# Layer-0 input normalisation: scaled activations produced before the squares, a wider square buffer, and a later place for the sum of squares on the tensor engine

A Trainium2 kernel in raw Bass, reviewed for correctness before it was run.

## The reference

~~~python
import math
import jax, jax.numpy as jnp
from jax import lax
import numpy as np
D_MODEL = 1024
BATCH = 1
SEQ = 512
DEPTH = 2
N_META = 16
C_CONV = D_MODEL
CONV_K = 31
HEAD_DIM = 64
N_HEADS = D_MODEL // (2 * HEAD_DIM)
V_DIM = 2 * HEAD_DIM
Q_W = N_HEADS * 2 * HEAD_DIM
K_W = N_HEADS * 2 * HEAD_DIM
V_W = N_HEADS * V_DIM
GATE_W = 2 * D_MODEL
N_IN = 2 * C_CONV + Q_W + K_W + V_W + GATE_W
SPLITS = (2 * C_CONV, 2 * C_CONV + Q_W, 2 * C_CONV + Q_W + K_W, 2 * C_CONV + Q_W + K_W + V_W)
D_FF = 4 * D_MODEL
ROPE_THETA = 10000.0
BLOCK_Q = 128
NORM_EPS = 1e-6
SUBLN_EPS = 1e-5
kernel_name = 'hybrid_conformer_conv_diff_attn_gated'
def rms_norm(t, g, eps=NORM_EPS):
    t32 = t.astype(jnp.float32)
    y = t32 * lax.rsqrt(jnp.mean(t32 * t32, axis=-1, keepdims=True) + eps)
    return (y * g.astype(jnp.float32)).astype(t.dtype)
def layer_norm(t, g, b, eps=NORM_EPS):
    t32 = t.astype(jnp.float32)
    mu = jnp.mean(t32, axis=-1, keepdims=True)
    var = jnp.mean(jnp.square(t32 - mu), axis=-1, keepdims=True)
    y = (t32 - mu) * lax.rsqrt(var + eps)
    return (y * g.astype(jnp.float32) + b.astype(jnp.float32)).astype(t.dtype)
def rope_tables(n_pos, dim):
    inv = 1.0 / (ROPE_THETA ** (jnp.arange(0, dim, 2, dtype=jnp.float32) / dim))
    ang = jnp.arange(n_pos, dtype=jnp.float32)[:, None] * inv[None, :]
    return jnp.cos(ang), jnp.sin(ang)
def apply_rope(t, cos, sin):
    c = cos[None, :, None, None, :]
    s = sin[None, :, None, None, :]
    t32 = t.astype(jnp.float32)
    t1, t2 = jnp.split(t32, 2, axis=-1)
    return jnp.concatenate([t1 * c - t2 * s, t2 * c + t1 * s], axis=-1).astype(t.dtype)
def causal_depthwise_conv(a, w, b):
    y = lax.conv_general_dilated(a, w.reshape(CONV_K, 1, C_CONV).astype(a.dtype), window_strides=(1,),
                                 padding=[(CONV_K - 1, 0)], dimension_numbers=('NWC', 'WIO', 'NWC'),
                                 feature_group_count=C_CONV)
    return y + b
def diff_attention(q, k, v, lam):
    L = q.shape[1]
    scale = HEAD_DIM ** -0.5
    outs = []
    for i in range(L // BLOCK_Q):
        kend = (i + 1) * BLOCK_Q
        qs = q[:, i * BLOCK_Q:kend]
        ks = k[:, :kend]
        vs = v[:, :kend]
        s = jnp.einsum('bqhcd,bkhcd->bchqk', qs, ks).astype(jnp.float32) * scale
        q_pos = i * BLOCK_Q + jnp.arange(BLOCK_Q)
        k_pos = jnp.arange(kend)
        mask = k_pos[None, :] <= q_pos[:, None]
        s = jnp.where(mask, s, -jnp.inf)
        p = jax.nn.softmax(s, axis=-1)
        a = p[:, 0] - lam * p[:, 1]
        outs.append(jnp.einsum('bhqk,bkhe->bqhe', a.astype(vs.dtype), vs))
    return jnp.concatenate(outs, axis=1)
def setup_inputs(seed: int = 0) -> dict:
    key = jax.random.key(seed)
    ks = jax.random.split(key, 20)
    f32 = jnp.float32
    nrm = lambda k, shape, s: jax.random.normal(k, shape, f32) * s
    return {
        'x': nrm(ks[0], (BATCH, SEQ, D_MODEL), 1.0),
        'meta_tokens': nrm(ks[1], (N_META, D_MODEL), 1.0),
        'norm_mix': 1.0 + nrm(ks[2], (DEPTH, D_MODEL), 0.02),
        'w_in': nrm(ks[3], (DEPTH, D_MODEL, N_IN), D_MODEL ** -0.5),
        'b_glu': nrm(ks[4], (DEPTH, 2 * C_CONV), 0.02),
        'conv_w': nrm(ks[5], (DEPTH, CONV_K, C_CONV), CONV_K ** -0.5),
        'conv_b': nrm(ks[6], (DEPTH, C_CONV), 0.02),
        'conv_ln_g': 1.0 + nrm(ks[7], (DEPTH, C_CONV), 0.02),
        'conv_ln_b': nrm(ks[8], (DEPTH, C_CONV), 0.02),
        'w_pw': nrm(ks[9], (DEPTH, C_CONV, D_MODEL), C_CONV ** -0.5),
        'b_pw': nrm(ks[10], (DEPTH, D_MODEL), 0.02),
        'q_norm': 1.0 + nrm(ks[11], (DEPTH, HEAD_DIM), 0.02),
        'k_norm': 1.0 + nrm(ks[12], (DEPTH, HEAD_DIM), 0.02),
        'lambdas': nrm(ks[13], (DEPTH, 4, HEAD_DIM), 0.1),
        'subln': 1.0 + nrm(ks[14], (DEPTH, V_DIM), 0.02),
        'w_o': nrm(ks[15], (DEPTH, D_MODEL, D_MODEL), D_MODEL ** -0.5),
        'norm_mlp': 1.0 + nrm(ks[16], (DEPTH, D_MODEL), 0.02),
        'w_up': nrm(ks[17], (DEPTH, D_MODEL, D_FF), D_MODEL ** -0.5),
        'w_down': nrm(ks[18], (DEPTH, D_FF, D_MODEL), 0.5 * D_FF ** -0.5),
    }
def reference(x, meta_tokens, norm_mix, w_in, b_glu, conv_w, conv_b, conv_ln_g, conv_ln_b, w_pw, b_pw,
              q_norm, k_norm, lambdas, subln, w_o, norm_mlp, w_up, w_down):
    B, S, D = x.shape
    L = S + N_META
    Lp = -(-L // BLOCK_Q) * BLOCK_Q
    meta = jnp.broadcast_to(meta_tokens[None].astype(x.dtype), (B, N_META, D))
    h = jnp.concatenate([meta, x, jnp.zeros((B, Lp - L, D), x.dtype)], axis=1)
    cos, sin = rope_tables(Lp, HEAD_DIM)
    for l in range(DEPTH):
        lam_init = 0.8 - 0.6 * math.exp(-0.3 * l)
        u = rms_norm(h, norm_mix[l])
        proj = u @ w_in[l]
        glu_in, q, k, v, gates = jnp.split(proj, SPLITS, axis=-1)
        a = glu_in + b_glu[l]
        a = a[..., :C_CONV] * jax.nn.sigmoid(a[..., C_CONV:])
        a = causal_depthwise_conv(a, conv_w[l], conv_b[l])
        a = jax.nn.silu(layer_norm(a, conv_ln_g[l], conv_ln_b[l]))
        y_conv = a @ w_pw[l] + b_pw[l]
        q = apply_rope(rms_norm(q.reshape(B, Lp, N_HEADS, 2, HEAD_DIM), q_norm[l]), cos, sin)
        k = apply_rope(rms_norm(k.reshape(B, Lp, N_HEADS, 2, HEAD_DIM), k_norm[l]), cos, sin)
        v = v.reshape(B, Lp, N_HEADS, V_DIM)
        lp = lambdas[l].astype(jnp.float32)
        lam = jnp.exp(jnp.sum(lp[0] * lp[1])) - jnp.exp(jnp.sum(lp[2] * lp[3])) + lam_init
        o = diff_attention(q, k, v, lam)
        o = rms_norm(o, subln[l], SUBLN_EPS) * (1.0 - lam_init)
        y_attn = o.reshape(B, Lp, D)
        g_conv, g_attn = jnp.split(gates, 2, axis=-1)
        merged = jax.nn.sigmoid(g_conv) * y_conv + jax.nn.sigmoid(g_attn) * y_attn
        h = h + merged @ w_o[l]
        u = rms_norm(h, norm_mlp[l])
        h = h + jnp.square(jax.nn.relu(u @ w_up[l])) @ w_down[l]
    return h[:, N_META:N_META + S]
_drawn_inputs = setup_inputs
def setup_inputs(seed=0):
    import zlib
    import numpy as np
    out = dict(_drawn_inputs(seed))
    spreads = {}
    factors = {'norm_mix': 2.897,
     'b_glu': 5.955,
     'conv_b': 3.32,
     'conv_ln_g': 5.775,
     'conv_ln_b': 6.531,
     'b_pw': 3.861,
     'q_norm': 5.998,
     'k_norm': 7.381,
     'subln': 5.524,
     'norm_mlp': 3.897}
    for name, (base, spread) in spreads.items():
        noise = np.random.default_rng([zlib.crc32(name.encode()), seed]).standard_normal(out[name].shape)
        drawn = base * np.exp(spread * noise) if base else spread * noise
        out[name] = __import__('jax').numpy.asarray(drawn.astype(out[name].dtype))
    for name, factor in factors.items():
        out[name] = (out[name] * factor).astype(out[name].dtype)
    return out
~~~

## The kernel before

This version passed the check below.

Parts that the change does not touch are left out, as marked.

~~~python
import math
from contextlib import ExitStack
import numpy as np
import concourse.bass as bass
from concourse import mybir
ACT = mybir.ActivationFunctionType
ALU = mybir.AluOpType
AX_X = mybir.AxisListType.X
F32 = mybir.dt.float32
F32R = mybir.dt.float32r
BF16 = mybir.dt.bfloat16
I32 = mybir.dt.int32
ds = bass.ds
P = 128
LAYERS = 2
D = 1024
NT = D // P
SEQ = 512
META = 16
T = META + SEQ
TAPS = 31
PAD = TAPS - 1
HEADS = 8
HD = 64
NORM_EPS = 1e-6
SUBLN_EPS = 1e-5
SCALE = HD ** -0.5
MASKED = -1e30
ROPE_THETA = 10000.0
TOK = [(0, META)] + [(META + P * i, P) for i in range(SEQ // P)]
NTOK = len(TOK)
SLAB = NT * 2 * P
N_GLU, N_QKV, N_GATE, N_PW, N_O, N_MLP = 8, 12, 8, 4, 4, 32
S_QKV = N_GLU
S_GATE = S_QKV + N_QKV
S_PW = S_GATE + N_GATE
S_O = S_PW + N_PW
S_MLP = S_O + N_O
SLABS = S_MLP + N_MLP
MLP_ORDER = [("up", 0), ("up", 1), ("down", 0), ("up", 2), ("down", 1), ("up", 3), ("down", 2), ("down", 3)]
A_GLU, A_GATE, A_PW, A_O, A_MLP = 0, 16, 32, 40, 48
A_TILES = A_MLP + 64
V_NMIX, V_NMLP, V_BA, V_BG, V_CB, V_LNG, V_LNB, V_BPW, V_SUB, V_CW = 0, 8, 16, 24, 32, 40, 48, 56, 64, 65
V_N = V_CW + NT * TAPS
R_COS, R_SIN, R_QN, R_KN, R_LAM = 0, NTOK * HD, 2 * NTOK * HD, 2 * NTOK * HD + HD, 2 * NTOK * HD + 2 * HD
R_N = R_LAM + 4 * HD
WIDTH = [META + P * i for i in range(NTOK)]
E_OFF = [1344, 1200, 928, 528, 0]
E_N = 1360
S_AT = {4: 0, 3: 0, 2: 0, 1: 272, 0: 432, "tail": 416}
FRONT = 512
GROUPS = [[2, 1, 0, "tail"], [4], [3]]
EARLY = 11
EARLY_TILES = 6
LATE = [(ch + j, k) for ch in range(0, NT, 2) for k in range(EARLY if ch < EARLY_TILES else 0, TAPS) for j in range(2)]
HEAD_TAPS = range(PAD - META + 1, TAPS)
BLOCK = {(4, 1): 0, (4, 2): 1, (4, 3): 2, (4, 4): 3, (3, 1): 4, (3, 2): 5, (3, 3): 6, (1, 1): 7,
         (2, 1): 8, (2, 2): 9, (0, 0): 10, (1, 0): 11, (2, 0): 12, (3, 0): 13, (4, 0): 14}
ROUNDS = [[(4, 1), (4, 2), (4, 3), (4, 4)], [(3, 1), (3, 2), (3, 3), (1, 1)], [(2, 1), (2, 2), (0, 0)],
          [(1, 0), (2, 0), (3, 0), (4, 0)]]
class Count:
    def __init__(self, eng, sem):
        self.eng, self.sem, self.n, self.off = eng, sem, 0, None
    def value(self, back=0):
        return self.n - back if self.off is None else self.off + (self.n - back)
    def mark(self, ins):
        ins.then_inc(self.sem, 1)
        self.n += 1
    def link(self, ins, back=0):
        self.mark(ins)
        if self.off is not None or self.n > back:
# ... lines 72 to 74 left out
    def leave(self, turns):
        assert self.n - self.start == self.per, (self.n - self.start, self.per)
        self.n, self.off = self.start + turns * self.per, None
def announce(eng, ins, sem, value):
    ins.then_inc(sem, 1)
    eng.wait_ge(sem, value)
def turns(eng, n, body, chain=None, per=0, peel=False):
    if peel:
        body(0)
# ... lines 84 to 101 left out
EARLY_GATES = 8
def schedule(layer, stage):
# ... lines 104 to 116 left out
    if stage:
        after = {-1: pv, 3: y, 4: [("q", pair)], 7: [("k", pair, 0)], 9: s(h0, 0), 10: e(h0, 0), 13: s(h0, 1), 14: e(h0, 1),
                 16: s(h0, 2) + [("k", pair, 1)] + e(h0, 2), 19: s(h1, 0) + [("t", h0, 0)], 20: [("t", h0, 1)] + e(h1, 0), 21: [("pv", h0)] + s(h1, 1) + e(h1, 1),
                 24: s(h1, 2) + e(h1, 2), 25: [("y", h0)], 27: [("t", h1, 0)], 28: [("t", h1, 1)]}
    steps, n = list(after.get(-1, [])), len(b_tiles(layer))
    after = {k if k < 18 else k - 2 * (3 * NTOK - n): what for k, what in after.items()}
    for j in range(n):
        if after.get(2 * j):
            steps += [("tile", j, 0)] + after[2 * j] + [("tile", j, 1)]
        else:
            steps.append(("tile", j, None))
        steps += after.get(2 * j + 1, [])
    return steps
# ... lines 130 to 144 left out
                    order += [("y", layer, x)] + ([("y0", layer, x)] if meta else [])
    return {name: n for n, name in enumerate(order)}
ROUND = transpose_rounds()
def build(nc, x_t, w_slabs, pvecs, rows_in, ident_in, mask_in, identb_in, out, h_spill):
    ctx = ExitStack()
    with ctx:
        sem = lambda name: ctx.enter_context(nc.semaphore(name))
        base = -(-nc.sbuf_base // 64) * 64
        def region(size):
            nonlocal base
            at, base = base, base + -(-size // 32) * 32
            return at
        def at(name, shape, dt, offset):
            return nc.alloc_sbuf_tensor_at(name, shape, dt, offset=offset)
        ROW = T * 4
        r_a, r_u, r_x, r_o = region(NT * ROW), region(2 * NT * ROW), region(NT * (T + PAD) * 4), region(NT * ROW)
        r_p, r_w = region(4 * NT * ROW + 288), region(6 * SLAB * 4)
        h = at("h", [P, NT, T], F32, r_a)
        conv = at("conv", [P, NT, T], F32, r_a)
        u = at("u", [P, 2, NT, T], F32R, r_u)
        xg = at("xg", [P, NT, T + PAD], F32, r_x)
        down_tmp = at("down_tmp", [P, T], F32, r_x)
        sumsq = at("sumsq", [P, T], F32, r_x + ROW)
        sq = at("sq", [P, 2, T], F32, r_x + 2 * ROW)
        o_t = at("o_t", [P, NT, T], F32, r_o)
        glu_g = at("glu_g", [P, 2, T], F32, r_o)
        glu_s = at("glu_s", [P, 2, T], F32, r_o + 2 * ROW)
        glu_a = at("glu_a", [P, 2, T], F32, r_o + 4 * ROW)
        rows = at("rows", [P, R_N], F32, r_o + 6 * ROW)
        tap = at("tap", [P, NT, META], F32, r_o + 6 * ROW)
        relu = at("relu", [P, 2, T], F32, r_o)
        relu2 = at("relu2", [P, T], F32, r_o + 2 * ROW)
        c = r_p
        tabs = at("tabs", [P, 2, 2, NTOK, HD], F32, c); c += 4 * NTOK * HD * 4
        rtmp = at("rtmp", [P, NTOK, 2 * P], F32, c); c += NTOK * 2 * P * 4
        raw = at("raw", [P, 2, NTOK, 2 * P], F32, c); c += 2 * NTOK * 2 * P * 4
        assert EARLY_GATES * ROW <= c - r_p
        qk = at("qk", [P, 2, 2, 2, T], F32R, c); c += 8 * ROW
        v_sb = at("v_sb", [P, 2, NTOK, 2 * P], F32, c); c += 2 * NTOK * 2 * P * 4
        e = at("e", [P, 2, E_N], F32, c); c += 2 * E_N * 4
        a_t = at("a_t", [P, 15, P], F32, c); c += 15 * P * 4
        es_eps = at("es_eps", [P, 2, 8], F32, c); c += 2 * 8 * 4
        squares = at("squares", [P, 4, HD], F32, c); c += 4 * HD * 4
        s_tail = at("s_tail", [P, 2, T - FRONT], F32, c); c += 2 * (T - FRONT) * 4
        nw_a, nw_v, nw_y = (at(x, [P, 2 * 4 * NTOK], F32, c + 160 * k) for k, x in enumerate(["nw_a", "nw_v", "nw_y"])); c += 480
        assert c <= r_w
        sg = at("sg", [P, 2 * NT, T], F32, r_p)
        cact = at("cact", [P, 2, NT, T], F32R, r_p + 2 * NT * ROW)
        ln_mean, ln_rs, ln_t = (at(x, [P, T], F32, r_x + k * ROW) for k, x in enumerate(["ln_mean", "ln_rs", "ln_t"]))
        ln_sq = at("ln_sq", [P, 4, T], F32, r_x + 4 * ROW)
        g_tmp = at("g_tmp", [P, 2, T], F32, r_x + 4 * ROW)
        m_tmp = at("m_tmp", [P, 2, T], F32, r_x + 6 * ROW)
        u2 = at("u2", [P, 2, NT, T], F32R, r_p)
        hid_b = at("hid_b", [P, 2, NT, T], F32R, r_p + 2 * NT * ROW)
# ... lines 199 to 207 left out
        r_inv2 = small("r_inv2", [P, T])
        pvec = small("pvec", [P, V_N])
        ident = small("ident", [P, P])
        ones = small("ones", [P, P])
# ... lines 212 to 220 left out
        q_scale = small("q_scale", [P, NTOK, 4])
        mx = small("mx", [P, 2, 6])
        nb = small("nb", [P, 2, 6])
        es = small("es", [P, 2, 6])
        er = small("er", [P, 2, 6])
        osq = small("osq", [P, 6])
        assert base <= nc.sbuf_usable_end, (base, nc.sbuf_usable_end)
        psum = ctx.enter_context(nc.psum_tensor("psum", [P, 8, 512], F32))
        S_BANK, T_BANK, CONV_BANK = 2, 4, (6, 7)
        ST_BANK = (6, 7)
        SUM_BANK, SUM_COL = 6, 304
        in_landed = sem("in_landed")
        h_landed = [sem(f"h_landed{k}") for k in range(4)]
        pv_landed, rows_landed = sem("pv_landed"), sem("rows_landed")
        w_landed = [sem("w_landed0"), sem("w_landed1")]
        spilled, reloaded, stored = sem("spilled"), sem("reloaded"), sem("stored")
        w_ready, w_used = sem("w_ready"), sem("w_used")
        w_high = sem("w_high")
        a_full, b_full, s_full, t_full = (sem(x) for x in ("a_full", "b_full", "s_full", "t_full"))
        st_full = sem("st_full")
        a_free, b_free, t_free = ([sem(f"{x}{k}") for k in range(2)] for x in ("a_free", "b_free", "t_free"))
        const_ready = sem("const_ready")
        h_new = sem("h_new")
        u_hi, u_ready = sem("u_hi"), sem("u_ready")
        ms_ready, sqrt_ready = sem("ms_ready"), sem("sqrt_ready")
        ln_ready = sem("ln_ready")
        glu_sig, glu_out = sem("glu_sig"), sem("glu_out")
        conv_head, centred, squared, sq_used = (sem(x) for x in ("conv_head", "centred", "squared", "sq_used"))
        var_ready, dev_ready = sem("var_ready"), sem("dev_ready")
        silu_in, silu_hi, cact_ready = sem("silu_in"), sem("silu_hi"), sem("cact_ready")
        roped, raw_clear, turned = sem("roped"), sem("raw_clear"), sem("turned")
        qk_hi = sem("qk_hi")
        max_ready, exp_done, p_ready = sem("max_ready"), sem("exp_done"), sem("p_ready")
        o_sq = sem("o_sq")
        lam_in, lam_exp = sem("lam_in"), sem("lam_exp")
        gate_out = sem("gate_out")
        m_in, m_hi, m_ready = sem("m_in"), sem("m_hi"), sem("m_ready")
        hid_hi, hid_ready = sem("hid_hi"), sem("hid_ready")
        v_chain, a_chain, p_chain = sem("v_chain"), sem("a_chain"), sem("p_chain")
        block = ctx.enter_context(nc.Block())
        def mid4(ap, n):
            return ap.rearrange("p t (o d) -> p t o d", o=1).to_broadcast([P, ap.shape[1], n, ap.shape[2]])
        def a_ps(layer, slot, full=False):
            lo, n, k = (0, T, 2) if full else span(layer)
            return psum[:, 2 * slot:2 * slot + k, 0:n // k]
        def row(ap, layer, full=False):
            lo, n, k = (0, T, 2) if full else span(layer)
            return ap[:, lo:lo + n].rearrange("p (a b) -> p a b", a=k)
        def rown(ap, i, layer, full=False):
            lo, n, k = (0, T, 2) if full else span(layer)
            return ap[:, ds(i, 1), lo:lo + n].rearrange("p o (a b) -> p (o a) b", a=k)
        def a_wait(eng, layer, slab, tile, k, col):
# ... lines 273 to 287 left out
        def last_pv(layer, hh):
            return ("pv", layer, hh - 1) if hh else ("pv", layer - 1, HEADS - 1)
        def st_ps(layer, full=False):
            lo, n, k = (0, T, 2) if full else span(layer)
            if full:
                return psum[:, SUM_BANK:SUM_BANK + k, 0:n // k]
            return psum[:, ST_BANK[0]:ST_BANK[k - 1] + 1:ST_BANK[1] - ST_BANK[0], 0:n // k]
# ... lines 295 to 417 left out
        def _(pe):
            def a_tile(layer, slot, b, col, src, full=False, waits=None, blocks=range(NT)):
                lo, n, k = (0, T, 2) if full else span(layer)
                n //= k
# ... lines 422 to 430 left out
                return last
            def a_slabs(layer, slab, tile, n_turns, src, ready, full=False, hooks=()):
                s0, n0 = layer * SLABS + slab, layer * A_TILES + tile
                def body(i, hooks=()):
                    hooks = list(hooks)
                    for b in range(2):
# ... lines 437 to 447 left out
                if n_turns > 1:
                    with pe.Fori(int(bool(hooks)), n_turns) as i:
                        body(i)
            def partition_sums(layer, ready, value, src, full=False, cols=False):
                lo, n, k = (0, T, 2) if full else span(layer)
                n //= k
# ... lines 454 to 459 left out
                last.then_inc(st_full, 1)
            def channel_sums(layer, ready, value, srcs, done, begins=True, ends=True):
                lo, n, k = span(layer)
                n //= k
# ... lines 464 to 517 left out
            def values(layer, hh):
# ... lines 519 to 528 left out
                if 0 in q_tiles(layer):
                    bank = t_round(("o0", layer, hh))
                    nc.tensor.matmul(psum[0:META, bank, 0:P], a_t[0:META, BLOCK[0, 0], 0:META], v_sb[0:META, hh // 2 % 2, 0, cut],
                                     start=True, stop=True).then_inc(t_full, 1)
            def y_transposes(layer, hh):
                pv_read_wait(pe, layer, hh)
# ... lines 535 to 541 left out
            def qk_transposes(layer, pair, name, head):
                x = "qk".index(name)
                pe.wait_ge(roped, (layer * 4 + pair) * 2 + x + 1)
                if head == 0:
# ... lines 546 to 548 left out
                            last = nc.tensor.transpose(psum[:, bank, (2 * y_ + hh) * META:(2 * y_ + hh + 1) * META],
                                                       raw[0:META, y_, 0, hh * P:hh * P + P], ident[0:META, 0:META])
                    last.then_inc(t_full, 1)
                for hh in range(2) if head is None else [head]:
                    bank = t_round((name, layer, pair, hh))
                    for t in range(1, NTOK):
                        last = nc.tensor.transpose(psum[:, bank, (t - 1) * P:t * P], raw[:, x, t, hh * P:hh * P + P], ident[:])
                    last.then_inc(t_full, 1)
            def early_gate(layer, k, part):
                slab, n = layer * SLABS + S_GATE + k // 2, layer * A_TILES + A_GATE + k
                if part == 0:
                    if k % 2 == 0:
                        pe.wait_ge(w_ready, slab + 1)
                    if k:
                        pe.wait_ge(a_free[(k - 1) % 2], (n - 1) // 2 + 1)
                    else:
                        b_read_wait(pe, b_before(layer, 4))
                last = a_tile(layer, 0, slab % 2, k % 2, u, blocks=range(part * NT // 4, (part + 1) * NT // 4))
                if part == 3:
                    last.then_inc(w_used if k % 2 else a_full, 1)
            pe.wait_ge(const_ready, 1)
            pe.wait_ge(in_landed, 48)
            for layer in range(LAYERS):
                a_slabs(layer, 0, A_GLU, N_GLU // 2, u, (u_ready, layer * 2 * NT), full=True,
                        hooks=[lambda: partition_sums(layer, u_ready, (layer * 2 + 1) * NT, sumsq, full=True, cols=True)])
                pe.wait_ge(a_free[0], layer * A_TILES // 2 + NT)
                for stage in range(5):
                    tiles, n = b_tiles(layer), b_before(layer, stage)
                    for step, x, *c in schedule(layer, stage):
                        if step == "tile":
                            what, t = tiles[x]
                            slab = layer * SLABS + S_QKV + 3 * stage + "vqk".index(what)
                            pe.wait_ge(w_ready, slab + 1)
                            b_tile(layer, n + x, slab % 2, t, c[0])
                        elif step == "gate":
                            early_gate(layer, x, c[0])
                        elif step in ("q", "k"):
                            qk_transposes(layer, x, step, c[0] if c else None)
                        elif step == "s":
                            if (x, *c) == (0, 0):
                                pe.wait_ge(a_free[1], layer * A_TILES // 2 + NT)
                            scores(layer, x, c[0])
                        elif step == "t":
                            transposes(layer, x, c[0])
                        elif step == "pv":
                            values(layer, x)
                        elif step == "y":
                            y_transposes(layer, x)
                pe.wait_ge(exp_done, (layer + 1) * HEADS * 2 * 3)
# ... lines 598 to 602 left out
                def squares_summed():
                    for i in range(NT):
                        pe.wait_ge(squared, layer * NT + i + 1)
                        channel_sums(layer, None, 0, [ln_sq[:, i % 4, :]], st_full if i == NT - 1 else sq_used, begins=i == 0, ends=i == NT - 1)
                a_slabs(layer, S_GATE + 4, A_GATE + 8, 1, u, None, hooks=[squares_summed, last_y])
                a_slabs(layer, S_GATE + 6, A_GATE + 12, 1, u, None)
                a_slabs(layer, S_PW, A_PW, 2, cact, (cact_ready, layer * NT))
                a_slabs(layer, S_O, A_O, 2, u, (m_ready, layer * NT))
                for k, (what, g) in enumerate(MLP_ORDER):
                    if what == "up":
                        a_slabs(layer, S_MLP + 4 * k, A_MLP + 8 * k, 2, u2, (u_ready, (layer * 2 + 1) * NT))
                        if g == 0:
                            partition_sums(layer, u_ready, (layer * 2 + 2) * NT, sumsq)
                    else:
                        a_slabs(layer, S_MLP + 4 * k, A_MLP + 8 * k, 2, hid[g % 2], (hid_ready, (layer * 4 + g) * NT))
        @block.scalar
        def _(act):
            chain = Count(act, a_chain)
            link = chain.link
            def norm_tile(i, k, par, layer, gain, dst, full=False):
                if not (isinstance(k, int) and k < 2):
                    act.wait_ge(u_ready, k - 1)
                lo, n, _ = (0, T, 2) if full else span(layer)
                nc.scalar.activation(sq[:, par, lo:lo + n],
                                     h[:, ds(i, 1), lo:lo + n].rearrange("p o n -> p (o n)"), ACT.Square)
                nc.scalar.mul(dst[:, 0, ds(i, 1), lo:lo + n].rearrange("p o n -> p (o n)"),
                              h[:, ds(i, 1), lo:lo + n].rearrange("p o n -> p (o n)"), pvec[:, ds(gain + i, 1)]).then_inc(u_hi, 1)
            def b_evict(layer, pair, j, what, t):
                n = b_before(layer, pair) + j
# ... lines 632 to 637 left out
                if what == "v":
                    if t == 0 and (layer or pair > 1):
                        before = ("pv", layer, 2 * pair - 3) if pair > 1 else ("pv", layer - 1, HEADS - 1)
                        act.wait_ge(t_full, ROUND[before] + 1)
                        if pair > 1 and 0 in q_tiles(layer):
                            act.wait_ge(t_full, ROUND["o0", layer, 2 * pair - 3] + 1)
                    nc.scalar.mul(v_sb[0:tn, pair % 2, t, :], psum[0:tn, n % 2, 0:2 * P], rs_t[0:tn, t:t + 1]).then_inc(b_free[n % 2], 1)
                else:
                    x = "qk".index(what)
# ... lines 647 to 661 left out
            def exps(layer, hh, n):
# ... lines 663 to 667 left out
                for c in range(2):
# ... lines 669 to 672 left out
                    for i in GROUPS[n]:
                        if i in q_tiles(layer):
                            tn, w = TOK[i][1], min(WIDTH[i], FRONT)
                            ins = nc.scalar.activation(e[0:tn, c, E_OFF[i]:E_OFF[i] + w], psum[0:tn, banks[c], S_AT[i]:S_AT[i] + w], ACT.Exp,
                                                       bias=nb[0:tn, c, i:i + 1], scale=q_scale[0:tn, i, x:x + 1], accum_out=es[0:tn, c, i:i + 1])
                    ins.then_inc(exp_done, 1)
            def at_evict(layer, hh, half):
                g = layer * HEADS + hh
# ... lines 681 to 693 left out
            def o_squares(layer, hh):
# ... lines 695 to 700 left out
                if 0 in q_tiles(layer):
                    n = ROUND["o0", layer, hh]
                    act.wait_ge(t_full, n + 1)
                    link(nc.scalar.activation(y[0:META, 0, :], psum[0:META, T_BANK + n % 2, 0:P], ACT.Square, accum_out=osq[0:META, 0:1]))
                    nc.scalar.copy(y[0:META, 0, :], psum[0:META, T_BANK + n % 2, 0:P]).then_inc(t_free[n % 2], 1)
                for i in range(1, NTOK):
                    last = nc.scalar.activation(y[:, i, :], psum[:, T_BANK + pv % 2, (i - 1) * P:i * P], ACT.Square, accum_out=osq[:, i:i + 1])
                last.then_inc(o_sq, 1)
            def y_evict(layer, hh):
# ... lines 710 to 712 left out
                act.wait_ge(t_full, n + 1)
                nc.scalar.mul(o_t[:, hh, META:T], psum[:, T_BANK + n % 2, :], sub_g[:, 0:1]).then_inc(t_free[n % 2], 1)
                if 0 in q_tiles(layer):
                    n = ROUND["y0", layer, hh]
                    act.wait_ge(t_full, n + 1)
                    nc.scalar.mul(o_t[:, hh, 0:META], psum[:, T_BANK + n % 2, 0:META], sub_g[:, 0:1]).then_inc(t_free[n % 2], 1)
            def qk_evict(layer, pair, name, head):
                x = "qk".index(name)
                if head == 0:
                    n = ROUND["meta", layer, pair]
                    act.wait_ge(t_full, n + 1)
                    x0 = 0 if 0 in q_tiles(layer) else 1
                    nc.scalar.copy(qk[:, x0:2, :, 0, 0:META], psum[:, T_BANK + n % 2, 2 * x0 * META:4 * META].rearrange("p (x h m) -> p x h m", x=2 - x0, h=2)).then_inc(qk_hi, 1)
                for hh in range(2) if head is None else [head]:
                    n = ROUND[name, layer, pair, hh]
                    act.wait_ge(t_full, n + 1)
                    nc.scalar.copy(qk[:, x, hh, 0, META:T], psum[:, T_BANK + n % 2, :]).then_inc(qk_hi, 1)
            act.wait_ge(const_ready, 1)
            for layer in range(LAYERS):
                lo, n, k = span(layer)
                if layer == 0:
                    act.dma_start(pvec[:], pvecs[layer]).then_inc(pv_landed, 16)
                    act.wait_ge(pv_landed, 16)
                    for i in range(NT):
                        act.wait_ge(h_landed[i // 2], 16)
                        norm_tile(i, i, i % 2, 0, V_NMIX, u, full=True)
                if layer == 0:
                    act.dma_start(rows[:], rows_in[layer]).then_inc(rows_landed, 16)
                act.wait_ge(ms_ready, layer + 1)
                nc.scalar.activation(r_inv[:], r_inv2[:], ACT.Sqrt).then_inc(sqrt_ready, 1)
                with act.Fori(0, NT // 2) as i:
                    for j in range(2):
                        act.wait_ge(a_free[0], a_read(layer, A_GLU, i * 2 + j))
                        nc.scalar.activation(glu_s[:, j, :], glu_g[:, j, :], ACT.Sigmoid, bias=pvec[:, ds(i * 2 + (V_BG + j), 1)]).then_inc(glu_sig, 1)
                act.wait_ge(lam_in, layer + 1)
                nc.scalar.activation(lam[:, 0:2], lam[:, 0:2], ACT.Exp).then_inc(lam_exp, 1)
                for stage in range(5):
                    for step, x, *c in schedule(layer, stage):
                        if step == "tile" and c[0] != 0:
                            b_evict(layer, stage, x, *b_tiles(layer)[x])
                        elif step in ("q", "k"):
                            qk_evict(layer, x, step, c[0] if c else None)
                        elif step == "e":
                            exps(layer, x, c[0])
                        elif step == "t":
                            at_evict(layer, x, c[0])
                        elif step == "pv":
                            o_squares(layer, x)
                        elif step == "y":
                            y_evict(layer, x)
# ... lines 763 to 767 left out
                for i in range(NT):
                    act.wait_ge(centred, layer * NT + i + 1)
                    if i >= 4:
                        act.wait_ge(sq_used, layer * (NT - 1) + i - 3)
                    nc.scalar.activation(ln_sq[:, i % 4, lo:lo + n], conv[:, i, lo:lo + n], ACT.Square).then_inc(squared, 1)
                gate_sigmoid(EARLY_GATES - 1, EARLY_GATES)
                act.wait_ge(var_ready, layer + 1)
# ... lines 775 to 777 left out
                for i in range(NT):
                    act.wait_ge(silu_in, layer * NT + i + 1)
                    link(nc.scalar.activation(conv[:, i, lo:lo + n], conv[:, i, lo:lo + n], ACT.Silu,
                                              bias=pvec[:, V_LNB + i:V_LNB + i + 1], scale=pvec[:, V_LNG + i:V_LNG + i + 1]))
                    nc.scalar.copy(cact[:, 0, i, lo:lo + n], conv[:, i, lo:lo + n]).then_inc(silu_hi, 1)
                gate_sigmoid(EARLY_GATES + 2, 2 * NT)
# ... lines 784 to 794 left out
                for kk, (what, g) in enumerate(MLP_ORDER):
                    if what == "up":
                        r0 = (layer * 4 + g) * NT
                        def body(i):
                            for j in range(2):
# ... lines 800 to 804 left out
                                nc.scalar.activation(hid[g % 2][:, 0, ds(i * 2 + j, 1), lo:lo + n].rearrange("p o n -> p (o n)"),
                                                     relu[:, j, lo:lo + n], ACT.Square).then_inc(hid_hi, 1)
                        turns(act, NT // 2, body, peel=not r0)
                    elif g == 3 and layer + 1 < LAYERS:
                        act.wait_ge(u_ready, (layer * 2 + 2) * NT)
                        act.dma_start(pvec[:], pvecs[layer + 1]).then_inc(pv_landed, 16)
                        act.dma_start(rows[:], rows_in[layer + 1]).then_inc(rows_landed, 16)
                        act.wait_ge(pv_landed, 16 * (layer + 2))
# ... lines 813 to 819 left out
        def _(dve):
            chain = Count(dve, v_chain)
            link = chain.link
            V = nc.vector
            def norm_tile(i, k, par, layer, gain, dst, full=False):
                lo, n, _ = (0, T, 2) if full else span(layer)
                dve.wait_ge(u_hi, k + 1)
                link(V.tensor_tensor(sumsq[:, lo:lo + n], sumsq[:, lo:lo + n], sq[:, par, lo:lo + n], ALU.add))
                announce(dve, V.scalar_tensor_tensor(out=dst[:, 1, ds(i, 1), lo:lo + n], in0=h[:, ds(i, 1), lo:lo + n],
# ... lines 829 to 843 left out
            def rope_stats(layer, pair):
                G = 4 * NTOK
# ... lines 846 to 871 left out
            def silu_lo(layer, i):
                lo, n, _ = span(layer)
                dve.wait_ge(silu_hi, layer * NT + i + 1)
                V.tensor_tensor(cact[:, 1, i, lo:lo + n], conv[:, i, lo:lo + n], cact[:, 0, i, lo:lo + n], ALU.subtract).then_inc(cact_ready, 1)
            def maxima(layer, hh, n):
                step = (layer * HEADS + hh) * 3 + n
# ... lines 878 to 908 left out
            def subln_stats(layer, hh):
                g = layer * HEADS + hh
                dve.wait_ge(o_sq, g + 1)
                link(V.scalar_tensor_tensor(out=nw_v[:, 0:NTOK], in0=osq[:, 0:NTOK], scalar=1.0 / P, in1=es_eps[:, hh % 2, 0:NTOK], op0=ALU.mult, op1=ALU.add))
                rsqrt(NTOK)
            def subln(layer, hh, stats=True):
                pv = ROUND["pv", layer, hh]
                if stats:
                    subln_stats(layer, hh)
                for i in q_tiles(layer):
# ... lines 919 to 921 left out
                    else:
                        n = ROUND["o0", layer, hh]
                        dve.wait_ge(t_free[n % 2], n // 2 + 1)
                        src = y[0:META, 0, :]
                    ins = V.tensor_scalar(y[0:tn, i, :], src, nw_y[0:tn, i:i + 1], None, ALU.mult)
                    if i == 0:
                        chain.mark(ins)
                    elif i == NTOK - 1:
                        announce(dve, ins, t_free[pv % 2], pv // 2 + 1)
                    else:
                        chain.mark(ins)
                dve.wait_ge(v_chain, chain.value())
            def qk_evict(layer, pair, name, head=None):
                x = "qk".index(name)
                hi = (layer * 4 + pair) * 5 + 2 * x
                hi += name == "k"
                if head == 0:
                    n = ROUND["meta", layer, pair]
                    dve.wait_ge(qk_hi, hi)
                    for y_ in range(0 if 0 in q_tiles(layer) else 1, 2):
                        ins = V.tensor_tensor(qk[:, y_, :, 1, 0:META], psum[:, T_BANK + n % 2, 2 * y_ * META:(2 * y_ + 2) * META].rearrange("p (h m) -> p h m", h=2),
                                              qk[:, y_, :, 0, 0:META], ALU.subtract)
                    ins.then_inc(t_free[n % 2], 1)
                for hh in range(2) if head is None else [head]:
                    n = ROUND[name, layer, pair, hh]
                    dve.wait_ge(qk_hi, hi + hh + 1)
                    V.tensor_tensor(qk[:, x, hh, 1, META:T], psum[:, T_BANK + n % 2, :], qk[:, x, hh, 0, META:T], ALU.subtract).then_inc(t_free[n % 2], 1)
            def gate(layer, k):
                a_wait(dve, layer, S_GATE, A_GATE, k // 2, k % 2)
                slot = 0 if k < EARLY_GATES else k % 2
                V.tensor_tensor(row(sg[:, k, :], layer), a_ps(layer, slot), row(r_inv[:], layer), ALU.mult).then_inc(a_free[k % 2], 1)
            V.memset(ones[:], 1.0).then_inc(const_ready, 1)
            for buf in (es, mx, osq, ms_t, ssq):
                link(V.memset(buf[:], 1.0))
            for layer in range(LAYERS):
                lo, n, k = span(layer)
                lam_init = 0.8 - 0.6 * math.exp(-0.3 * layer)
                dve.wait_ge(pv_landed, 16 * (layer + 1))
                if layer == 0:
                    link(V.memset(sumsq[:], 0.0))
                    for i in range(NT):
                        dve.wait_ge(h_landed[i // 2], 16)
                        norm_tile(i, i, i % 2, 0, V_NMIX, u, full=True)
                dve.wait_ge(st_full, layer * 4 + 1)
                announce(dve, V.tensor_scalar(row(r_inv2[:], layer, True), st_ps(layer, True), 1.0 / D, NORM_EPS, ALU.mult, ALU.add), ms_ready, layer + 1)
                dve.wait_ge(sqrt_ready, layer + 1)
                link(V.reciprocal(r_inv[:], r_inv[:]))
                newton(r_inv[:], r_inv2[:], glu_a[:, 1, :])
                link(V.memset(xg[:, :, 0:PAD], 0.0))
                def glu_body(i):
                    early = []
                    if not isinstance(i, int):
                        early = [(ch, k) for k in range(EARLY) for ch in range(2)]
                    def some_early(m):
                        for _ in range(m):
                            if early:
                                ch, k = early.pop(0)
                                link(conv_tap(layer, i * 2 - 2, ch, k, False, k == EARLY - 1), back=1)
                    for j in range(2):
                        k = i * 2 + j
                        a_wait(dve, layer, 0, A_GLU, k, 0)
                        V.tensor_tensor(row(glu_g[:, j, :], layer, True), a_ps(layer, 2 if isinstance(i, int) and j else 0, True), row(r_inv[:], layer, True), ALU.mult).then_inc(a_free[0], 1)
                        some_early(5)
                        a_wait(dve, layer, 0, A_GLU, k, 1)
                        announce(dve, V.tensor_tensor(row(glu_a[:, j, :], layer, True), a_ps(layer, 1, True), row(r_inv[:], layer, True), ALU.mult), a_free[1], a_read(layer, A_GLU, k))
                        dve.wait_ge(glu_sig, k + (layer * NT + 1))
                        announce(dve, V.scalar_tensor_tensor(out=xg[:, ds(k, 1), PAD:PAD + T], in0=glu_a[:, j:j + 1, :], scalar=pvec[:, ds(k + V_BA, 1)],
                                                      in1=glu_s[:, j:j + 1, :], op0=ALU.add, op1=ALU.mult), glu_out, k + (layer * NT + 1))
                        some_early(6)
                glu_body(0)
                for t, (t0, tn) in enumerate(TOK):
                    link(V.tensor_scalar(ms_t[0:tn, t:t + 1], psum[0:tn, SUM_BANK, SUM_COL + 2 * t:SUM_COL + 2 * t + 1], 1.0 / D, NORM_EPS, ALU.mult, ALU.add))
                link(V.tensor_scalar(eps_t[:], ms_t[:], NORM_EPS, None, ALU.mult))
                link(V.tensor_copy(nw_v[:, 0:8], ms_t[:]))
                rsqrt(8)
# ... lines 997 to 999 left out
                link(V.tensor_tensor(lp[:, :, 0, :], lp[:, :, 0, :], lp[:, :, 1, :], ALU.mult))
                announce(dve, V.tensor_reduce(lam[:, 0:2], lp[:, :, 0, :], AX_X, ALU.add), lam_in, layer + 1)
                link(V.tensor_scalar(sub_g[:], pvec[:, V_SUB:V_SUB + 1], 1.0 - lam_init, None, ALU.mult))
                if layer:
                    dve.wait_ge(spilled, 16 * NT * layer)
# ... lines 1005 to 1008 left out
                dve.wait_ge(lam_exp, layer + 1)
                link(V.tensor_tensor(lam[:, 2:3], lam[:, 1:2], lam[:, 0:1], ALU.subtract))
                link(V.tensor_scalar(lam[:, 3:4], lam[:, 2:3], -lam_init, None, ALU.add))
                H2 = HD // 2
                for x, gain in enumerate((R_QN, R_KN)):
# ... lines 1014 to 1171 left out
def kernel(**inputs):
# ... lines 1173 to 1207 left out
    rep = lambda v: np.tile(v.reshape(1, -1), (P, 1))
# ... lines 1209 to 1213 left out
    for name, a in [("x_t", x_t), ("w_slabs", w_slabs), ("pvecs", pvecs), ("rows", rows), ("ident", ident), ("mask", mask), ("identb", ident.astype(ml_dtypes.bfloat16))]:
        arrays[name] = np.ascontiguousarray(a)
        args.append(nc.dram_tensor(name, arrays[name].shape, mybir.dt.from_np(arrays[name].dtype), kind="ExternalInput").ap())
    out = nc.dram_tensor("out", (P, NT, SEQ), F32, kind="ExternalOutput").ap()
    spill = nc.dram_tensor("h_spill", (P, NT, T), F32, kind="Internal").ap()
# ... lines 1219 to 1222 left out
~~~

## The change

The change shortens the path to the first GLU matmul of layer 0. The scalar engine first produces all eight gain-scaled high parts of `u`, and the vector engine follows with the low parts, so the tensor engine's inputs no longer queue behind the squares. The squares then go into eight separate slots of the still idle `xg` region. They are summed in place, with tile 0's square as the seed instead of a memset, and the tensor engine takes the partition sums one hook later under their own semaphore.

~~~diff
--- before.py
+++ after.py
@@ -165,8 +165,10 @@
         xg = at("xg", [P, NT, T + PAD], F32, r_x)
         down_tmp = at("down_tmp", [P, T], F32, r_x)
         sumsq = at("sumsq", [P, T], F32, r_x + ROW)
         sq = at("sq", [P, 2, T], F32, r_x + 2 * ROW)
+        sq_all = at("sq_all", [P, NT, T], F32, r_x)
+        SQ_AT = [1, 0] + list(range(2, NT))
         o_t = at("o_t", [P, NT, T], F32, r_o)
         glu_g = at("glu_g", [P, 2, T], F32, r_o)
         glu_s = at("glu_s", [P, 2, T], F32, r_o + 2 * ROW)
         glu_a = at("glu_a", [P, 2, T], F32, r_o + 4 * ROW)
@@ -241,8 +243,9 @@
         a_free, b_free, t_free = ([sem(f"{x}{k}") for k in range(2)] for x in ("a_free", "b_free", "t_free"))
         const_ready = sem("const_ready")
         h_new = sem("h_new")
         u_hi, u_ready = sem("u_hi"), sem("u_ready")
+        x_sq, x_summed = sem("x_sq"), sem("x_summed")
         ms_ready, sqrt_ready = sem("ms_ready"), sem("sqrt_ready")
         ln_ready = sem("ln_ready")
         glu_sig, glu_out = sem("glu_sig"), sem("glu_out")
         conv_head, centred, squared, sq_used = (sem(x) for x in ("conv_head", "centred", "squared", "sq_used"))
@@ -569,9 +572,10 @@
             pe.wait_ge(const_ready, 1)
             pe.wait_ge(in_landed, 48)
             for layer in range(LAYERS):
                 a_slabs(layer, 0, A_GLU, N_GLU // 2, u, (u_ready, layer * 2 * NT), full=True,
-                        hooks=[lambda: partition_sums(layer, u_ready, (layer * 2 + 1) * NT, sumsq, full=True, cols=True)])
+                        hooks=[lambda: partition_sums(layer, u_ready, (layer * 2 + 1) * NT, sumsq, full=True, cols=True)] if layer else
+                        [lambda: None, lambda: partition_sums(layer, x_summed, 1, sumsq, full=True, cols=True)])
                 pe.wait_ge(a_free[0], layer * A_TILES // 2 + NT)
                 for stage in range(5):
                     tiles, n = b_tiles(layer), b_before(layer, stage)
                     for step, x, *c in schedule(layer, stage):
@@ -734,9 +738,11 @@
                     act.dma_start(pvec[:], pvecs[layer]).then_inc(pv_landed, 16)
                     act.wait_ge(pv_landed, 16)
                     for i in range(NT):
                         act.wait_ge(h_landed[i // 2], 16)
-                        norm_tile(i, i, i % 2, 0, V_NMIX, u, full=True)
+                        nc.scalar.mul(u[:, 0, i, :], h[:, i, :], pvec[:, V_NMIX + i:V_NMIX + i + 1]).then_inc(u_hi, 1)
+                    for i in range(NT):
+                        nc.scalar.activation(sq_all[:, SQ_AT[i], :], h[:, i, :], ACT.Square).then_inc(x_sq, 1)
                 if layer == 0:
                     act.dma_start(rows[:], rows_in[layer]).then_inc(rows_landed, 16)
                 act.wait_ge(ms_ready, layer + 1)
                 nc.scalar.activation(r_inv[:], r_inv2[:], ACT.Sqrt).then_inc(sqrt_ready, 1)
@@ -957,12 +963,20 @@
                 lo, n, k = span(layer)
                 lam_init = 0.8 - 0.6 * math.exp(-0.3 * layer)
                 dve.wait_ge(pv_landed, 16 * (layer + 1))
                 if layer == 0:
-                    link(V.memset(sumsq[:], 0.0))
                     for i in range(NT):
                         dve.wait_ge(h_landed[i // 2], 16)
-                        norm_tile(i, i, i % 2, 0, V_NMIX, u, full=True)
+                        dve.wait_ge(u_hi, i + 1)
+                        V.scalar_tensor_tensor(out=u[:, 1, i, :], in0=h[:, i, :], scalar=pvec[:, V_NMIX + i:V_NMIX + i + 1], in1=u[:, 0, i, :],
+                                               op0=ALU.mult, op1=ALU.subtract).then_inc(u_ready, 1)
+                    for i in range(1, NT):
+                        dve.wait_ge(x_sq, i + 1)
+                        ins = V.tensor_tensor(sumsq[:], sumsq[:], sq_all[:, SQ_AT[i], :], ALU.add)
+                        if i < NT - 1:
+                            link(ins)
+                        else:
+                            announce(dve, ins, x_summed, 1)
                 dve.wait_ge(st_full, layer * 4 + 1)
                 announce(dve, V.tensor_scalar(row(r_inv2[:], layer, True), st_ps(layer, True), 1.0 / D, NORM_EPS, ALU.mult, ALU.add), ms_ready, layer + 1)
                 dve.wait_ge(sqrt_ready, layer + 1)
                 link(V.reciprocal(r_inv[:], r_inv[:]))
~~~

## The check

The check is the build for the chip, then a run in the instruction-level simulator with its race detector on. The run must end, and the outputs must be finite and agree with the reference within bounds. The ways it can end:

A. it passes
B. a data race: two accesses to the same memory (SBUF, PSUM or DRAM) that nothing orders, a PSUM bank conflict among them
C. a semaphore race: a wait that different increments can meet, or an increment or clear that is not ordered with a wait and can change what the wait sees
D. deadlock or hang: instructions wait on each other for ever, whether the build finds the cycle, the simulator stops, or the run times out
E. NaN or inf turns up in an output or on the way
F. wrong values: finite, but they differ from the reference by more than the check allows
G. a read of memory that was never written or still holds another tile's data, or an access out of bounds
H. the build refuses the kernel: no space, an operand or instruction that the hardware rules do not allow, or a check of the builder such as low-precision accumulation
I. the chip stops the program with an error

## The review, before the run

**Layout of the square buffer.** `sq_all` starts at `r_x` with a row of `T*4 = ROW = 2112` bytes, and `sumsq` is at `r_x + ROW`, so it is slot 1. `SQ_AT = [1, 0, 2, ..., 7]` sends tile 0's square into `sumsq`. Tile 1 goes to slot 0 and the others to their own slots, so no addend aliases the accumulator. The 16896 bytes fit in the 17856 bytes of `xg`. Tile 0's Square writes all 528 columns, so dropping the memset leaves no unwritten byte. The order of addition is unchanged.

**ACT to DVE.** ACT increments `x_sq` once per square, eight in all. The first add handles i=1 and waits for 2, so both the seed and its addend have landed. The last add waits for 8. The first six adds go through `link`, which waits on the add itself, and the seventh waits through `announce(dve, ins, x_summed, 1)`. The read-modify-write of `sumsq` is therefore ordered.

**DVE to PE and reuse of `r_x`.** PE reads `sumsq` after `x_summed >= 1`, which has a single increment. DVE next writes this region in `V.memset(xg[:, :, 0:PAD], 0.0)`. That follows `dve.wait_ge(st_full, layer * 4 + 1)`, which the last sum matmul raises. The other aliases (`ln_*`, `g_tmp`, `m_tmp`, `down_tmp`, `sq`) belong to later stages.

**`h` against `conv`.** These share `r_a`, and ACT now reads `h` later than before. The early conv taps on DVE come after its wait for `x_sq >= 8`. Any engine that follows `glu_out` is also behind that wait. No layer-0 write into `h` that could arrive earlier is visible.

**`u_hi` and `u_ready`.** Both still gain exactly 8 in the layer-0 input normalisation, so the later bases such as `(layer * 2 + 1) * NT` hold. DVE waits `u_hi >= i + 1` before reading the high part. The increment on the low part then carries both halves to PE. Dropping the self-wait is harmless: the following adds touch none of `u`, and later rewrites of `u` come after PE has consumed it. `pvec` and `h` are covered by `pv_landed` and `h_landed` on both engines.

**Shapes and dtypes.** `u[:, 0, i, :]`, `h[:, i, :]` and the one-column `pvec` slices match the old operands with a static index. Two more semaphores stay below the 256 on the core, of which some are reserved.

**Least trusted place: the hook position.** The list `[lambda: None, lambda: partition_sums(layer, x_summed, 1, ...)]` moves the sums one hook later, and the lines of `a_slabs` that call the hooks are not shown. In the peeled GLU trip, the first slab's two tiles use slots 0 and 1. The second slab's first tile uses slot 2, and its second tile needs slot 1 again and so `a_free[1]`. DVE frees slot 1 only after `st_full`.

- If hooks run after every tile, the sums follow the second tile and need no freed slot.
- If they run between the two columns of a slab, the sums follow the slot-2 tile and still need no freed slot.
- If they run once after a whole slab, PE would wait for `a_free[1]` while DVE waits for `st_full`, and the run would hang.

The timing favours the per-tile reading. ACT needs about 16 × 0.63 µs for the multiplies and squares, so the sum is ready roughly one GLU tile after `u`. A shift of one tile fits that delay. With slab-level hooks the old place would already follow two tiles, and a shift would have no purpose. Under either workable reading the sums use banks 6 and 7, apart from the GLU slots in banks 0 to 5.

**Numerics.** The same products and sums are computed, so no drift is expected.

Chances: A 0.84, B 0.04, C 0.01, D 0.07, E 0.005, F 0.015, G 0.01, H 0.005, I 0.005.

Forecast: A.

## The result

The version read memory that it had not written, or went out of bounds.

~~~text
RuntimeError: Attempt to read data for sbuf tensor sumsq_54 (id: 11) accessed memory that's potentially conflicting with
  - sq_all_56 (line 158, 
~~~

## The repair

A later version passed the same check. Against the failing version:

~~~diff
--- before.py
+++ after.py
@@ -160,20 +160,20 @@
         r_a, r_u, r_x, r_o = region(NT * ROW), region(2 * NT * ROW), region(NT * (T + PAD) * 4), region(NT * ROW)
         r_p, r_w = region(4 * NT * ROW + 288), region(6 * SLAB * 4)
         h = at("h", [P, NT, T], F32, r_a)
         conv = at("conv", [P, NT, T], F32, r_a)
         u = at("u", [P, 2, NT, T], F32R, r_u)
         xg = at("xg", [P, NT, T + PAD], F32, r_x)
         down_tmp = at("down_tmp", [P, T], F32, r_x)
         sumsq = at("sumsq", [P, T], F32, r_x + ROW)
         sq = at("sq", [P, 2, T], F32, r_x + 2 * ROW)
-        sq_all = at("sq_all", [P, NT, T], F32, r_x)
-        SQ_AT = [1, 0] + list(range(2, NT))
+        sq_all = at("sq_all", [P, NT - 2, T], F32, r_x + 2 * ROW)
+        sq_of = [sumsq[:], down_tmp[:]] + [sq_all[:, i, :] for i in range(NT - 2)]
         o_t = at("o_t", [P, NT, T], F32, r_o)
         glu_g = at("glu_g", [P, 2, T], F32, r_o)
         glu_s = at("glu_s", [P, 2, T], F32, r_o + 2 * ROW)
         glu_a = at("glu_a", [P, 2, T], F32, r_o + 4 * ROW)
         rows = at("rows", [P, R_N], F32, r_o + 6 * ROW)
         tap = at("tap", [P, NT, META], F32, r_o + 6 * ROW)
         relu = at("relu", [P, 2, T], F32, r_o)
         relu2 = at("relu2", [P, T], F32, r_o + 2 * ROW)
         c = r_p
@@ -735,19 +735,19 @@
             for layer in range(LAYERS):
                 lo, n, k = span(layer)
                 if layer == 0:
                     act.dma_start(pvec[:], pvecs[layer]).then_inc(pv_landed, 16)
                     act.wait_ge(pv_landed, 16)
                     for i in range(NT):
                         act.wait_ge(h_landed[i // 2], 16)
                         nc.scalar.mul(u[:, 0, i, :], h[:, i, :], pvec[:, V_NMIX + i:V_NMIX + i + 1]).then_inc(u_hi, 1)
                     for i in range(NT):
-                        nc.scalar.activation(sq_all[:, SQ_AT[i], :], h[:, i, :], ACT.Square).then_inc(x_sq, 1)
+                        nc.scalar.activation(sq_of[i], h[:, i, :], ACT.Square).then_inc(x_sq, 1)
                 if layer == 0:
                     act.dma_start(rows[:], rows_in[layer]).then_inc(rows_landed, 16)
                 act.wait_ge(ms_ready, layer + 1)
                 nc.scalar.activation(r_inv[:], r_inv2[:], ACT.Sqrt).then_inc(sqrt_ready, 1)
                 with act.Fori(0, NT // 2) as i:
                     for j in range(2):
                         act.wait_ge(a_free[0], a_read(layer, A_GLU, i * 2 + j))
                         nc.scalar.activation(glu_s[:, j, :], glu_g[:, j, :], ACT.Sigmoid, bias=pvec[:, ds(i * 2 + (V_BG + j), 1)]).then_inc(glu_sig, 1)
                 act.wait_ge(lam_in, layer + 1)
@@ -965,19 +965,19 @@
                 dve.wait_ge(pv_landed, 16 * (layer + 1))
                 if layer == 0:
                     for i in range(NT):
                         dve.wait_ge(h_landed[i // 2], 16)
                         dve.wait_ge(u_hi, i + 1)
                         V.scalar_tensor_tensor(out=u[:, 1, i, :], in0=h[:, i, :], scalar=pvec[:, V_NMIX + i:V_NMIX + i + 1], in1=u[:, 0, i, :],
                                                op0=ALU.mult, op1=ALU.subtract).then_inc(u_ready, 1)
                     for i in range(1, NT):
                         dve.wait_ge(x_sq, i + 1)
-                        ins = V.tensor_tensor(sumsq[:], sumsq[:], sq_all[:, SQ_AT[i], :], ALU.add)
+                        ins = V.tensor_tensor(sumsq[:], sumsq[:], sq_of[i], ALU.add)
                         if i < NT - 1:
                             link(ins)
                         else:
                             announce(dve, ins, x_summed, 1)
                 dve.wait_ge(st_full, layer * 4 + 1)
                 announce(dve, V.tensor_scalar(row(r_inv2[:], layer, True), st_ps(layer, True), 1.0 / D, NORM_EPS, ALU.mult, ALU.add), ms_ready, layer + 1)
                 dve.wait_ge(sqrt_ready, layer + 1)
                 link(V.reciprocal(r_inv[:], r_inv[:]))
                 newton(r_inv[:], r_inv2[:], glu_a[:, 1, :])
~~~

## Why

**Fault.** Two tensors are laid over the same bytes, and a value is stored through one and read through the other.

`T` is 528, so `ROW` is 2112 bytes. `sumsq` sits at `r_x + ROW`. The new `sq_all = at("sq_all", [P, NT, T], F32, r_x)` starts at `r_x`, so its row 1 also begins at `r_x + 2112` and covers exactly `sumsq`. `SQ_AT = [1, 0] + list(range(2, NT))` makes this overlap the hand-over: tile 0's square goes to row 1 of `sq_all` and is meant to be the seed of `sumsq`.

**Order of events in layer 0.**

1. ACT runs `nc.scalar.activation(sq_all[:, SQ_AT[i], :], ...)`. For `i = 0` it writes row 1, and the simulator now holds those bytes as `sq_all`'s.
2. The change removed `link(V.memset(sumsq[:], 0.0))`. In the printed code no other write through `sumsq` comes before the adds.
3. DVE's first add has `i = 1`. It waits for `x_sq` at 2, so both squares have landed. It then runs `V.tensor_tensor(sumsq[:], sumsq[:], sq_all[:, SQ_AT[i], :], ALU.add)`, and the input `sumsq[:]` is a read of bytes last written as `sq_all`.

Here the simulator refuses a read of bytes that still belong to another tensor. The message fits: the read is of `sumsq_54` and the conflicting tensor is `sq_all_56`. Read from the code, the bytes hold the right number and the semaphores order the accesses; the repaired version, with the same addresses and waits, passes. What fails is which tensor owns them.

In the version before, the memset and every accumulate wrote through `sumsq`. The squares went through `sq`, at `r_x + 2 * ROW`, which does not meet it.

**Repair.** Three kinds of line matter:

- `sq_of = [sumsq[:], down_tmp[:]] + ...` makes tile 0's square a write through `sumsq`, so the later read uses the tensor that wrote.
- `sq_all` shrinks to `NT - 2` rows at `r_x + 2 * ROW`. It no longer overlaps `sumsq`, so accumulating into `sumsq` cannot disturb the ownership of rows still to be added. Tile 1 moves to `down_tmp`, at `r_x`, because the shrunken buffer no longer has that row.
- The ACT and DVE lines then use `sq_of[i]` for both writing and reading.

Every address stays the same: tile 0 at `r_x + ROW`, tile 1 at `r_x`, and tile `i` from 2 on at `r_x + i * ROW`. Waits, increments and order are unchanged too. The repair gives the same bytes consistent names and corrects no value. It satisfies the checker's ownership rule with that check still on.

**Not involved.** The repair leaves alone the hook shift `[lambda: None, lambda: partition_sums(...)]`, the semaphores `x_sq` and `x_summed`, and the reordering of the `u` halves. The repaired version passes with all of them.

**Not settled.** The tool text is cut off. It does not show the reading instruction, whether further tensors were listed, or what "line 158" counts. That the reader is the first add follows from code order. Whether ownership is kept per byte or per whole tensor is not shown; the overlap of row 1 is refused either way. Keeping the full `sq_all` and changing only the seed's write to `sumsq[:]` was not run.

## On a chip

Most likely only the checker objects, though neither version was run on a chip. The repaired program uses the same addresses, order and semaphores, and the Trainium skill's page "SBUF — State Buffer" describes an operand as a start address with steps and counts, with no tensor name for the hardware to compare.

## The review in hindsight

The step that fell short, though true of the bytes themselves, is in the first paragraph: "Tile 0's Square writes all 528 columns, so dropping the memset leaves no unwritten byte." The review had just worked out that row 1 of `sq_all` is `sumsq`. It then assumed without checking that a byte written under any name may be read under any other.

It tested for aliasing only as clobbering ("no addend aliases the accumulator"), and for ordering through `x_sq`, `link`, `x_summed` and `st_full`. Both findings are correct, and neither touches ownership.

The diff was enough to show it. The two `at(...)` lines create two tensors over the same bytes. The removed `V.memset(sumsq[:], 0.0)` was the write that gave `sumsq` its contents. In its place stands a write through `sq_all` and a read through `sumsq`. Asking through which tensor the bytes of `sumsq[:]` were last written would have pointed to G, which was given 0.01.

The place named as least trusted, the hook position, turned out sound: the repaired version keeps it and passes.

## What to carry to other kernels

Where tensors are placed by hand at overlapping offsets, check for every read that the last write to those bytes went through the same tensor, as well as that it was ordered and covered the range. Look hardest at a change that removes an initialising write and lets a value arrive through an alias. When one buffer's row is to serve as another's seed, write it through the tensor that will read it.
